# A change to a kernel

A Trainium2 kernel in raw Bass. Each change is traced through the code before it is run; then its result is given, and at the end why.

## The inputs

From the reference program:

~~~python
D_MODEL = 1024
BATCH = 1
SEQ = 256
DEPTH = 2
CHUNK = 64
N_MIXERS = 2
N_A = (DEPTH + 1) // 2
N_B = DEPTH // 2
NORM_EPS = 1e-6
MLA_HEADS = 8
QK_NOPE = 128
QK_ROPE = 64
QK_HEAD = QK_NOPE + QK_ROPE
V_HEAD = 128
Q_LORA = 384
KV_LORA = 256
ROPE_BASE = 10000.0
Q_BLOCK = 128
LRU_WIDTH = D_MODEL
LRU_HEADS = 8
LRU_BLOCK = LRU_WIDTH // LRU_HEADS
CONV_WIDTH = 4
LRU_C = 8.0
DENSE_FF = 2816
N_EXPERTS = 8
TOP_K = 2
EXPERT_FF = 3584
MAX_POS_OFFSET = 8192
kernel_name = "hybrid_mla_rglru_moe_stream_encoder"
~~~

The reference program's inputs, by name, type and shape:

~~~text
x: float32 [1, 256, 1024]
positions: int32 [1, 256]
norm_mix: float32 [2, 1024]
norm_ffn: float32 [2, 1024]
mla_w_in: float32 [1, 1024, 704]
mla_g_qa: float32 [1, 384]
mla_w_qb: float32 [1, 384, 1536]
mla_g_kva: float32 [1, 256]
mla_w_kvb: float32 [1, 256, 2048]
mla_g_qn: float32 [1, 192]
mla_g_kn: float32 [1, 192]
mla_w_o: float32 [1, 1024, 1024]
lru_w_in: float32 [1, 1024, 2048]
lru_b_in: float32 [1, 2048]
lru_conv_w: float32 [1, 4, 1024]
lru_conv_b: float32 [1, 1024]
lru_w_gate_a: float32 [1, 8, 128, 128]
lru_b_gate_a: float32 [1, 8, 128]
lru_w_gate_i: float32 [1, 8, 128, 128]
lru_b_gate_i: float32 [1, 8, 128]
lru_lambda: float32 [1, 1024]
lru_w_out: float32 [1, 1024, 1024]
lru_b_out: float32 [1, 1024]
ffn_w1: float32 [1, 1024, 2816]
ffn_w3: float32 [1, 1024, 2816]
ffn_w2: float32 [1, 2816, 1024]
moe_w_router: float32 [1, 1024, 8]
moe_b_router: float32 [1, 8]
moe_w1: float32 [1, 8, 1024, 3584]
moe_w3: float32 [1, 8, 1024, 3584]
moe_w2: float32 [1, 8, 3584, 1024]
~~~

## The kernel

This version passes the check below. Parts that the changes do not touch are left out, as marked.

~~~python
from contextlib import ExitStack
import numpy as np
import concourse.bass as bass
from concourse import mybir
ALU = mybir.AluOpType
ACT = mybir.ActivationFunctionType
AX = mybir.AxisListType
F32 = mybir.dt.float32
F32R = mybir.dt.float32r
I32 = mybir.dt.int32
U32 = mybir.dt.uint32
P = 128
BANK = 512
# ... lines 14 to 33 left out
        self.nc, self.base, self.at, self.end = nc, base, base, base + size
    def take(self, name, shape, dtype=F32):
        size = 4 * int(np.prod(shape[1:]))
        tensor = self.nc.alloc_sbuf_tensor_at(name, shape, dtype, offset=self.at)
        self.at += (size + 31) // 32 * 32
        assert self.at <= self.end, (name, self.at, self.end)
        return tensor
# ... lines 41 to 47 left out
        self.engine, self.sem, self.count = engine, sem, 0
# ... lines 49 to 53 left out
    def link(self, instruction):
        self.step(instruction)
        self.settle()
def encoder_trunk(nc, x, positions, norm_mix, norm_ffn, mla_w_in, mla_g_qa, mla_w_qb, mla_g_kva,
# ... lines 58 to 61 left out
    _, SEQ, D = x.shape
    TT = SEQ // P
    KD = D // P
# ... lines 65 to 74 left out
    FF = ffn_w1.shape[2]
# ... lines 76 to 89 left out
    U_WO = [add((0, rows_of(w_o, 2 * i, 2))) for i in range(4)]
    N_ATT = len(units)
    FSTEPS = FF // 256
    assert FF == 256 * FSTEPS
    U_F1, U_F3, U_F2 = {}, {}, {}
# ... lines 95 to 131 left out
    N_BODY = len(body_units)
# ... lines 133 to 138 left out
    order = [2, 7, 8, 11, 12, 13, 5, 6, 9, 10, 3, 4, 0, 1]
# ... lines 140 to 155 left out
    res = sbuf.take("residual", [P, TT, D])
    act_both = sbuf.take("act_both", [P, 2, KD * SEQ], F32R)
    act_hi, act_lo = act_both[:, 0, :], act_both[:, 1, :]
    mid = sbuf.skip(18432)
# ... lines 160 to 165 left out
    w_lo = [Region(nc, raw_region.base + i * UNIT * 4, UNIT * 4).take(f"w_lo{i}", [P, UNIT], F32R)
            for i in range(RAW_SLOTS)]
    ident = sbuf.take("ident", [P, P])
# ... lines 169 to 171 left out
    ones = sbuf.take("ones", [P, P])
    before = sbuf.take("before", [P, P])
# ... lines 174 to 177 left out
    sumsq = sbuf.take("sumsq", [P, 8])
    rstd = sbuf.take("rstd", [P, 8])
# ... lines 180 to 189 left out
    def over(base, size):
        return Region(nc, base, size)
    m = over(mid.base, 18432)
    trig = [m.take(f"trig{i}", [P, TT, HALF]) for i in range(4)]
    m = over(mid.base + 8192, 18432 - 8192)
    xn = m.take("x_normed", [P, TT, D])
    m = over(mid.base, 18432)
# ... lines 197 to 199 left out
    junk = m.take("squares", [P, Q_LORA])
    act_junk = m.take("act_squares", [P, Q_LORA])
    krT = m.take("kT_rope", [P, PAIRS, SEQ])
    m = over(mid.base, 18432)
# ... lines 204 to 209 stand in the diff
    lc_hi = m.take("lru_hi", [P, 2, SEQ], F32R)
    lc_lo = m.take("lru_lo", [P, 2, SEQ], F32R)
    homes = [m.at] + [raw_region.base + slot_of(N_PRE - RAW_SLOTS + s) * UNIT * 4 for s in range(KEPT)]
    xc, ra, iu, tm, ly_hi, ly_lo = [], [], [], [], [], []
    for s, home in enumerate(homes):
        m = over(home, UNIT * 4)
        for bufs, name in ((xc, "xb_conv"), (ra, "r_then_a"), (iu, "i_then_y"), (tm, "t_then_mult")):
            bufs.append(m.take(f"{name}{s}", [P, 2, SEQ]))
        ly_hi.append(over(home + 2048, 2048).take(f"lru_y_hi{s}", [P, 2, SEQ], F32R))
        ly_lo.append(over(home + 6144, 2048).take(f"lru_y_lo{s}", [P, 2, SEQ], F32R))
    a_squared = gate = xc
    m = over(mid.base, 18432)
    rx = m.take("router_x", [P, TT, D])
# ... lines 223 to 225 left out
    m = over(mid.base, 18432)
# ... lines 227 to 229 left out
    m = over(hi_region.base + MOE_AHEAD * UNIT * 4, (HI_SLOTS - MOE_AHEAD) * UNIT * 4)
# ... lines 231 to 233 left out
    fetched_x = m.take("fetched_rows", [P, D])
    m = over(mid.base + 18432 - 4096, 4096)
    y_out = m.take("expert_out", [P, D])
    far = over(raw_region.base + ATT_SLOTS * UNIT * 4, (RAW_SLOTS - ATT_SLOTS) * UNIT * 4)
# ... lines 238 to 244 left out
    act_squares = over(far.at, 5120).take("act_key_squares", [P, KV_LORA + HEADS * NOPE])
    qT = far.take("qT_nope", [P, HEADS, SEQ])
    qrT = far.take("qT_rope", [P, HEADS, SEQ])
    squares = over(far.at, 5632).take("key_squares", [P, KV_LORA + 2 * ROPE + HEADS * NOPE])
# ... lines 249 to 265 left out
    R_MIX, R_FFN, R_QA, R_KVA, R_QN, R_KN, R_BIN, R_CW, R_CB, R_BA, R_BI, R_LAM, R_BO, R_GR = (
# ... lines 267 to 280 left out
    normed = nc.dram_tensor("normed_tokens", [SEQ, D], F32, kind="Internal").ap()
    ctx = ExitStack()
    with ctx:
        ps = ctx.enter_context(nc.psum_tensor("ps", [P, 8, BANK], F32))
        def sem(name):
            return ctx.enter_context(nc.semaphore(name))
# ... lines 287 to 289 left out
        unit_used = sem("unit_used")
# ... lines 291 to 297 left out
        sq_act, sq_dve = sem("sq_act"), sem("sq_dve")
        rstd_ready = sem("rstd_ready")
        xn0_ready, xn_ready = sem("xn0_ready"), sem("xn_ready")
        xn_turned = sem("xn_turned")
        act_hi_ready, act_lo_ready = sem("act_hi_ready"), sem("act_lo_ready")
        sum_ready = sem("sum_ready")
        res_ready = sem("res_ready")
# ... lines 305 to 315 left out
        scores_ready, smax_ready, exp_ready = sem("scores_ready"), sem("smax_ready"), sem("exp_ready")
        probs_ready, probs_turned, probsT_ready = (
            sem("probs_ready"), sem("probs_turned"), sem("probsT_ready"))
        pv_ready, o_hi_ready, o_lo_ready = sem("pv_ready"), sem("o_hi_ready"), sem("o_lo_ready")
# ... lines 320 to 325 stand in the diff
        gate_ready, sig_ready, at_ready, v_ready, mult_ready = (
            sem("gate_ready"), sem("sig_ready"), sem("at_ready"), sem("v_ready"), sem("mult_ready"))
        y_ready, y_hi_ready, y_lo_ready = sem("y_ready"), sem("y_hi_ready"), sem("y_lo_ready")
        lam_exp, lam_ready = sem("lam_exp"), sem("lam_ready")
# ... lines 330 to 348 left out
        def experts(engine, body, prologue=None, last=None, extra=None):
            if prologue:
                prologue()
            for p in range(E // GROUP - 1 if last else E // GROUP):
                body(p * GROUP, p * GROUP, 0)
            if last:
                last(E - GROUP, E - GROUP, 0)
# ... lines 356 to 365 left out
        def column(e):
            return slice(e, e + 1) if isinstance(e, int) else bass.ds(e, 1)
        TURNS = sum(w // BANK for _, w in MCOLS)
        IN_BANKS = KD * GROUP * P // BANK
# ... lines 370 to 376 left out
        TURNS_DVE = [("K", 1), ("Q", 0), ("K", 3), ("Q", 1), ("Q", 2), ("Q", 3)]
        TURN_ORDER = [("K", 0), ("K", 1), ("R", 0), ("Q", 0), ("QR", 0), ("K", 2), ("K", 3), ("R", 1), ("Q", 1),
                      ("QR", 1), ("Q", 2), ("QR", 2), ("Q", 3), ("QR", 3)]
# ... lines 380 to 385 stand in the diff
            sp.dma_start(rows[0:R_FFN, :], vectors[0][1]).then_inc(mix_landed, 16)
            for c in range(2):
                for i in range(TT):
                    at = slice(c * BANK, (c + 1) * BANK)
                    sp.dma_start(res[:, i, at], x[0, i * P:(i + 1) * P, at]).then_inc((x_landed, x2_landed)[c], 16)
            for g, parts in enumerate(units):
                if g <= N_ATT:
                    users = [u for u in range(g) if slot_of(u) == slot_of(g)]
                    if users:
                        sp.wait_ge(unit_used, users[-1] + 1)
# ... lines 396 to 403 left out
                else:
                    sp.wait_ge(unit_used, g - RAW_SLOTS + 1)
# ... lines 406 to 409 left out
            def one_pass(base, d, e):
                one = slice(e, e + 1) if isinstance(e, int) else bass.ds(e, 1)
                w1, w3, w2 = (w[0, one] for w in (moe_w1, moe_w3, moe_w2))
                for u, (name, k0, n, c0, w) in enumerate(body_units):
# ... lines 414 to 416 left out
                    if isinstance(base, int) and base + d * N_BODY + u < RAW_SLOTS:
                        sp.wait_ge(unit_used, min(N_PRE + u - RAW_SLOTS + KEPT + 1, N_PRE))
                    else:
                        sp.wait_ge(unit_used, base + (d * N_BODY + N_PRE + u - RAW_SLOTS + 1))
                    sp.dma_start(dst, src.rearrange("o (k p) n -> p (o k) n", p=P)).then_inc(raw_landed[slot], 16)
            def body(n, e, off):
                base = held(sp, n * N_BODY)
# ... lines 424 to 430 left out
        def _(pool):
# ... lines 432 to 435 left out
            def norm(i):
                pool.wait_ge(sq_act, i + 1)
                pool.wait_ge(sq_dve, i + 1)
# ... lines 439 to 441 left out
            pool.affine_select(out=ident[:], in_=ident[:], compare_op=ALU.not_equal, fill=1.0,
                               base=0, pattern=[[-1, P]], channel_multiplier=1).then_inc(const_ready, 1)
# ... lines 444 to 459 left out
            own.step(pool.affine_select(out=before[:], in_=before[:], compare_op=ALU.is_gt, fill=0.0,
                                        base=0, pattern=[[1, P]], channel_multiplier=-1))
# ... lines 462 to 470 left out
            pool.memset(sumsq[:, 7:8], 0.0).then_inc(const_ready, 1)
# ... lines 472 to 474 left out
            pool.tensor_tensor(rstd[:, 2:6], rstd[:, 2:6], minus_half[:, 0:4], ALU.pow).then_inc(lat_rstd, 1)
# ... lines 476 to 495 left out
            pool.wait_ge(res_ready, R_PRE)
            for i in range(TT):
                pool.dma_start(out[0, i * P:(i + 1) * P, :], res[:, i, :]).then_inc(out_sem, 16)
# ... lines 499 to 546 left out
        def _(pe):
            def product(dst, a, b, start, stop):
                pe.matmul(dst, a[0], b[0], start=start, stop=False)
                pe.matmul(dst, a[0], b[1], start=False, stop=False)
                return pe.matmul(dst, a[1], b[0], start=False, stop=stop)
            def parts(pair, *index):
                return tuple(t[index] for t in pair)
            acts = (act_hi, act_lo)
            def token_block(k, i):
                return tuple(t[:, k * SEQ + i * P:k * SEQ + (i + 1) * P] for t in acts)
            def tokens(k):
                return tuple(t[:, k * SEQ:(k + 1) * SEQ] for t in acts)
            def cols_of(g, c0, n):
                return tuple(t[:, c0:c0 + n] for t in split_ap(g))
            def use(g):
                pe.wait_ge(lo_ready, g + 1)
            def warm(n):
                for _ in range(n):
                    pe.transpose(ps[:, 1, 0:P], ident[:], ident[:])
            pe.wait_ge(const_ready, 1)
            warm(5)
            pe.wait_ge(mix_landed, 16)
            pe.transpose(ps[:, 0, 0:R_FFN], rows[0:R_FFN, :], ident[0:R_FFN, 0:R_FFN]).then_inc(rows_turned, 1)
            warm(6)
            def turn_norm(i):
                src = xn if i else res
                if i:
                    pe.wait_ge(xn0_ready, i)
                    pe.wait_ge(xn_ready, i)
                for b in range(KD // 2):
                    if i == 0:
                        pe.wait_ge((x_landed, x2_landed)[b // 2], 16 * TT)
                    for kk in range(2):
                        for t in range(TT):
                            ins = pe.transpose(ps[:, 4 + b, kk * SEQ + t * P:kk * SEQ + (t + 1) * P],
                                               src[:, t, (2 * b + kk) * P:(2 * b + kk + 1) * P], ident[:])
                    ins.then_inc(xn_turned, 1)
            turn_norm(0)
            pe.wait_ge(cols_ready, 1)
            def turn_latents(*chunks):
                for c in chunks:
                    bank, half = lat_place(c)
                    for i in range(TT):
                        ins = pe.transpose(ps[:, bank, half * SEQ + i * P:half * SEQ + (i + 1) * P],
                                           hcat[:, i, c * P:(c + 1) * P], ident[:])
                ins.then_inc(lat_turned, 1)
            w = CAT // 2
            for k, g in enumerate(U_WIN):
                use(g)
                pe.wait_ge(act_lo_ready, k + 1)
                for i, c in ((0, 1), (1, 1), (0, 0), (1, 0)):
                    ins = product(ps[:, 2 * i + c, 0:w], token_block(k, i), cols_of(g, c * w, w), k == 0, k == KD - 1)
# ... lines 599 to 604 left out
                ins.then_inc(unit_used, 1)
                if k == 4:
                    pe.wait_ge(act_lo_ready, KD)
                    pe.wait_ge(vec_landed, 16 * (len(vectors) + 1))
                    pe.transpose(ps[:, 7, 0:P], rows[:], ident[:])
                    pe.matmul(ps[:, 7, P:2 * P], ident[:, R_GR:R_GR + 1].to_broadcast([P, P]), rows[:],
                              start=True, stop=True).then_inc(rows_turned, 1)
            lat = (lat_hi, lat_lo)
            for j, g in enumerate(U_KV):
                use(g)
# ... lines 615 to 630 left out
                ins.then_inc(unit_used, 1)
            def queries(j):
# ... lines 633 to 640 left out
                ins.then_inc(unit_used, 1)
            def turn(kind, p):
                bank = TURN_BANK[kind, p]
# ... lines 644 to 693 left out
            def scores(h):
# ... lines 695 to 699 left out
                bank = (h + 2) % 4
                for i in range(TT):
                    dst = ps[:, bank, i * P:i * P + (i + 1) * P]
# ... lines 703 to 706 left out
                    ins = pe.matmul(ps[:, bank, 2 * i * P:(2 * i + 1) * P], ident[:], mask[:],
                                    start=False, stop=True)
                ins.then_inc(scores_ready, 1)
            def turn_probs(h):
# ... lines 711 to 715 left out
                for j in range(3):
                    ins = pe.transpose(ps[:, 4 + h % 2, j * P:(j + 1) * P], pr[h % 4][:, j * P:(j + 1) * P],
                                       ident[:])
                ins.then_inc(probs_turned, 1)
            def values(h):
# ... lines 721 to 723 left out
                else:
                    pe.wait_ge(kqT_dve, 6)
                    pe.wait_ge(kqT_act, 8)
                pe.matmul(ps[:, 6 + h % 2, 0:SEQ], vt[:, 0, h, :], prT[h % 2][:, 0:SEQ],
# ... lines 728 to 742 stand in the diff
                        a = chunk_parts(kk, i)
                        for c in range(2):
# ... lines 745 to 754 stand in the diff
                    turn_last_queries()
                if h >= 2:
                    turn_probs(h - 2)
                if h >= 3:
# ... lines 759 to 761 left out
            attention_out(0)
            turn_probs(HEADS - 1)
            values(HEADS - 2)
            attention_out(1)
# ... lines 766 to 788 stand in the diff
                if s == 0:
                    pe.wait_ge(res_ready, 4)
                into_residual(U_F2[s], lambda kk, i: (f_hi[:, kk * SEQ + i * P:kk * SEQ + (i + 1) * P],
                                                      f_lo[:, kk * SEQ + i * P:kk * SEQ + (i + 1) * P]),
                              s == 0, s == FSTEPS - 1)
# ... lines 794 to 803 stand in the diff
                    if s:
                        pe.wait_ge(f_b_summed, s)
                    ffn_up(U_F3[s], s, 1)
            turn_norm(2)
            def lru_in(g, bank, counted=True):
                use(g)
                for c in range(2):
                    for k in range(KD):
                        if g == U_X[0] and c == 0:
                            pe.wait_ge(act_lo_ready, 2 * KD + k + 1)
                        ins = product(ps[:, bank, c * SEQ:(c + 1) * SEQ],
                                      cols_of(g, k * 256 + c * P, P), tokens(k), k == 0, k == KD - 1)
                if counted:
                    ins.then_inc(unit_used, 1)
            def lru_out(s):
                pe.wait_ge(y_lo_ready, s + 1)
                into_residual(U_O[s], lambda kk, i: (ly_hi[s][:, kk, i * P:(i + 1) * P], ly_lo[s][:, kk, i * P:(i + 1) * P]),
                              False, s == LSTEPS - 1)
            def lru_gates(s, done, count):
                if s == 0:
                    use(U_GA)
                pe.wait_ge(sig_ready, 4 * s)
                pe.wait_ge(xc_lo_ready, s + 1)
                for a in range(2):
                    for c in range(2):
                        ins = product(ps[:, 6 + a, c * SEQ:(c + 1) * SEQ],
                                      cols_of(U_GA, (a * LRU_HEADS + 2 * s + c) * P, P),
                                      (lc_hi[:, c, :], lc_lo[:, c, :]), True, True)
                ins.then_inc(done, count)
            def bias_rows():
                pe.wait_ge(res_ready, 8)
                for i in range(TT):
                    for k in range(KD):
                        bias = ident[:, R_BO + k:R_BO + k + 1].to_broadcast([P, P])
# ... lines 838 to 846 left out
            pe.wait_ge(act_lo_ready, 2 * KD + 2)
# ... lines 848 to 870 left out
            pe.wait_ge(res_ready, R_PRE)
# ... lines 872 to 903 left out
            def one_pass(bases, d, e, kind):
# ... lines 905 to 907 left out
                first = n + d if isinstance(n, int) else None
                def split(u):
                    pe.wait_ge(lo_ready, u_base + (u0 + u + 1))
                def turn(t):
                    pe.wait_ge(h_ready, t_base + (t0 + t + 1))
                    if t == 0:
                        if first is None:
                            pe.wait_ge(token_ready, held(pe, n + 1))
                        else:
                            pe.wait_ge(token_ready, min(first + 2, E))
# ... lines 918 to 934 left out
                def up(table, t, first_bank):
                    c0, w = MCOLS[t]
                    for j in range(UPS[t]):
# ... lines 938 to 946 left out
                        for k in range(nk):
                            kk = k0 + k
# ... lines 949 to 952 left out
                        ins.then_inc(unit_used, 1)
# ... lines 954 to 962 left out
                def down(t):
                    if t == 0 and not (isinstance(n, int) and n + d == 0):
                        pe.wait_ge(out_ready, h_base + h0)
                    for j in range(DOWNS[t]):
# ... lines 967 to 969 left out
                        last = kind == "last" and u == N_BODY - 1
# ... lines 971 to 977 left out
                        ins.then_inc(unit_used, 1)
# ... lines 979 to 995 left out
            def group(n, e, off, kind):
                bases = pass_bases(pe, n)
                for d in range(GROUP):
                    one_pass(bases, d, e + d, "mid" if d < GROUP - 1 else kind)
            experts(pe, lambda n, e, off: group(n, e, off, "next"), first_tokens,
                    lambda n, e, off: group(n, e, off, "last"),
                    lambda n, e, off: one_pass(pass_bases(pe, n), 0, e, "extra"))
        @block.scalar
        def _(act):
            split = [0]
            def hi(g):
# ... lines 1007 to 1009 left out
                if g >= HI_SLOTS:
                    act.wait_ge(unit_used, g - HI_SLOTS + 1)
                act.activation(w_hi[hi_slot(g)][:, 0:width[g]], raw[slot_of(g)][:, 0:width[g]],
                               ACT.Copy).then_inc(hi_ready, 1)
            def hi_piece(g, q):
                if q == 0:
# ... lines 1016 to 1018 left out
                    act.wait_ge(unit_used, g - HI_SLOTS + 1)
                at = slice(q * BANK, (q + 1) * BANK)
                ins = act.activation(w_hi[hi_slot(g)][:, at], raw[slot_of(g)][:, at], ACT.Copy)
                if q == 3:
                    ins.then_inc(hi_ready, 1)
            def norm_squares(i):
                if i == 0:
# ... lines 1026 to 1032 stand in the diff
                act.activation(xn[:, 0, :], res[:, 0, :], ACT.Copy, scale=rstd[:, 0:1]).then_inc(xn0_ready, 1)
            def norm_hi_block(i, gain, k):
                act.wait_ge(xn_turned, 4 * i + k // 2 + 1)
                act.activation(act_hi[:, k * SEQ:(k + 1) * SEQ], ps[:, 4 + k // 2, k % 2 * SEQ:(k % 2 + 1) * SEQ],
                               ACT.Copy, scale=cols[:, gain + k:gain + k + 1]).then_inc(act_hi_ready, 1)
            def norm_hi(i, gain):
                for k in range(KD):
                    norm_hi_block(i, gain, k)
            act.wait_ge(cols_ready, 1)
            for k in range(4):
                norm_hi_block(0, R_MIX, k)
            hi(0)
            for k in range(4, KD):
                norm_hi_block(0, R_MIX, k)
# ... lines 1047 to 1056 left out
            def take_cat(c, count):
                act.wait_ge(rstd_ready, 1)
                act.wait_ge(cat_done, count)
                w = CAT // 2
                act.activation(hcat[:, 0, c * w:(c + 1) * w], ps[:, c, 0:w], ACT.Copy,
                               scale=rstd[:, 0:1]).then_inc(cat_act, 1)
            def latent_hi(c, turned):
                act.wait_ge(lat_turned, turned)
                bank, half = lat_place(c)
                act.activation(lat_hi[:, c, :], ps[:, bank, half * SEQ:(half + 1) * SEQ], ACT.Copy,
# ... lines 1067 to 1074 left out
            act.activation(act_junk[:, 0:Q_LORA], hcat[:, 0, 0:Q_LORA], ACT.Square,
                           accum_out=sumsq[:, 2:3]).then_inc(cat_sq, 1)
            act.activation(act_squares[:, 0:KV_LORA], hcat[:, 0, Q_LORA:Q_LORA + KV_LORA], ACT.Square,
                           accum_out=sumsq[:, 4:5]).then_inc(cat_sq, 1)
# ... lines 1079 to 1083 left out
            def copy_keys(j):
                act.wait_ge(unit_used, U_KV[j] + 1)
                for c in range(2):
                    src = ps[:, 4 * j + c, :].rearrange("p (h d) -> p h d", h=2)
                    h = 4 * j + 2 * c
                    act.activation(kn[:, 0, h:h + 2, :], src[:, :, 0:NOPE], ACT.Copy,
                                   scale=rstd[:, 4:5]).then_inc(kv0_copied, 1)
            def copy_values(j):
                for c in range(2):
                    src = ps[:, 4 * j + c, :].rearrange("p (h d) -> p h d", h=2)
                    h = 4 * j + 2 * c
                    act.activation(vt[:, 0, h:h + 2, :], src[:, :, NOPE:], ACT.Copy,
                                   scale=rstd[:, 4:5]).then_inc(kv0_copied, 1)
# ... lines 1097 to 1106 left out
            def copy_queries(j):
                act.wait_ge(unit_used, U_Q[j] + 1)
                for i in range(TT):
                    dst = qn[:, i, 2 * j:2 * j + 2, :].rearrange("p h d -> p (h d)")
                    act.activation(dst, ps[:, 2 * j + i, 0:2 * QK_HEAD], ACT.Copy,
                                   scale=rstd[:, 2 + i:3 + i]).then_inc(q_copied, 1)
# ... lines 1113 to 1118 left out
            def turned_copy(kind, p):
                act.wait_ge(kq_turned, TURN_ORDER.index((kind, p)) + 1)
# ... lines 1121 to 1156 left out
            def exps(h):
# ... lines 1158 to 1160 left out
                for i in range(TT):
                    at = slice(i * P, i * P + (i + 1) * P)
# ... lines 1163 to 1170 left out
            def head_hi(h):
                act.wait_ge(pv_ready, h + 1)
                act.activation(act_hi[:, h * SEQ:(h + 1) * SEQ], ps[:, 6 + h % 2, 0:SEQ],
                               ACT.Copy).then_inc(o_hi_ready, 1)
            for h in range(HEADS + 3):
# ... lines 1176 to 1182 left out
                    head_hi(h - 3)
                if h < HEADS:
                    hi_piece(U_WO[h // 4], h % 4)
            hi(U_WO[2])
# ... lines 1187 to 1198 stand in the diff
                act.activation(f_hi[:], f_h[s % 2][:], ACT.Copy).then_inc(f_hi_ready, 1)
            hi(N_ATT + AHEAD - 1)
            hi(N_ATT + AHEAD)
            f_gate(0)
# ... lines 1203 to 1206 left out
            for s in range(1, FSTEPS):
                hi(U_F1[s] + AHEAD)
                f_gate(s)
                hi(U_F1[s] + AHEAD + 1)
                f_split(s)
                hi(U_F1[s] + AHEAD + 2)
            norm_squares(2)
            norm_apply(2)
            norm_hi(2, R_MIX + KD)
            def x_work(s):
                act.wait_ge(unit_used, U_X[s] + 1)
# ... lines 1218 to 1226 left out
            def sigmoids(s):
                if s < LSTEPS - 1:
                    act.wait_ge(gates_done, s + 1)
                else:
                    act.wait_ge(unit_used, U_G[0] + 1)
# ... lines 1232 to 1247 left out
            def gelu(s):
                act.wait_ge(unit_used, U_G[s] + 1)
# ... lines 1250 to 1293 left out
            act.wait_ge(sq_dve, 4)
# ... lines 1295 to 1298 left out
            for i in range(TT):
                act.wait_ge(rx_ready, 2 * (i + 1))
                act.activation(act_hi[:, i * D:(i + 1) * D], rx[:, i, :], ACT.Copy).then_inc(tok_hi_ready, 1)
# ... lines 1302 to 1315 left out
            def one_pass(bases, d, l_base, kind):
                u_base, t_base, v_base, h_base, n = bases
                u0, t0, v0, h0 = d * N_BODY + N_PRE, d * MSTEPS, d * TURNS, d * 2
                first = n + d if isinstance(n, int) else None
                def hi_of(u):
# ... lines 1321 to 1323 left out
                    act.wait_ge(unit_used, u_base + (u0 + u - MOE_AHEAD + 1))
                    act.activation(w_hi[hi_slot(N_PRE + u)][:], raw[slot][:], ACT.Copy).then_inc(hi_ready, 1)
                def silu(t):
                    w = MCOLS[t][1]
                    act.wait_ge(unit_used, u_base + (u0 + M_W1[t, UPS[t] - 1] + 1))
                    act.activation(e_h[:, 0:w], ps[:, 0:w // BANK, :].rearrange("p b n -> p (b n)"),
                                   ACT.Silu).then_inc(silu_ready, 1)
                def turned(t):
                    for b in range(MCOLS[t][1] // BANK):
                        act.wait_ge(h_turned, v_base + (v0 + 2 * t + b + 1))
                        act.activation(hT_hi[:, b * BANK:(b + 1) * BANK], ps[:, 6 + b, :], ACT.Copy).then_inc(hT_hi_ready, 1)
# ... lines 1335 to 1353 left out
                if kind != "last":
                    act.wait_ge(unit_used, u_base + (u0 + N_BODY))
# ... lines 1356 to 1358 left out
                for b in range(2):
                    if kind == "last":
                        act.wait_ge(*((half_summed, 1), (unit_used, u_base + (u0 + N_BODY)))[b])
# ... lines 1362 to 1376 left out
        def _(dve):
# ... lines 1378 to 1395 left out
            def norm_scale(i):
                if i == 0:
                    dve.wait_ge(x_landed, 16 * TT)
                    dve.wait_ge(x2_landed, 16 * TT)
                else:
                    dve.wait_ge(res_ready, 4 * i)
                dve.tensor_tensor_reduce(xn[:, 1, :], res[:, 1, :], res[:, 1, :], 1.0, 0.0, ALU.mult, ALU.add,
                                         sumsq[:, 1:2]).then_inc(sq_dve, 1)
            def norm_apply(i):
                dve.wait_ge(rstd_ready, i + 1)
                dve.tensor_scalar(xn[:, 1, :], res[:, 1, :], rstd[:, 1:2], None, ALU.mult).then_inc(xn_ready, 1)
            def norm_lo_block(i, gain, k):
                dve.wait_ge(act_hi_ready, KD * i + k // 2 * 2 + 2)
                at = slice(k * SEQ, (k + 1) * SEQ)
                dve.scalar_tensor_tensor(out=act_lo[:, at], in0=ps[:, 4 + k // 2, k % 2 * SEQ:(k % 2 + 1) * SEQ],
                                         scalar=cols[:, gain + k:gain + k + 1], in1=act_hi[:, at].bitcast(F32),
                                         op0=ALU.mult, op1=ALU.subtract).then_inc(act_lo_ready, 1)
            def norm_lo(i, gain):
                for k in range(KD):
                    norm_lo_block(i, gain, k)
            dve.wait_ge(rows_turned, 1)
            dve.tensor_copy(cols[:, 0:R_FFN], ps[:, 0, 0:R_FFN]).then_inc(cols_ready, 1)
# ... lines 1418 to 1448 left out
            dve.tensor_copy(cols[:, R_FFN:P], ps[:, 7, R_FFN:P]).then_inc(cols_ready, 2)
            lo(8)
            def take_cat(c):
                if c:
                    dve.wait_ge(cat_done, 2)
                else:
                    dve.wait_ge(unit_used, U_WIN[-1] + 1)
# ... lines 1456 to 1458 left out
            def latent_lo(n):
                c = LAT_ORDER[n]
                bank, half = lat_place(c)
# ... lines 1462 to 1465 left out
            dve.wait_ge(rstd_ready, 1)
# ... lines 1467 to 1471 left out
            dve.tensor_tensor_reduce(junk[:, 0:Q_LORA], hcat[:, 1, 0:Q_LORA], hcat[:, 1, 0:Q_LORA], 1.0, 0.0,
                                     ALU.mult, ALU.add, sumsq[:, 3:4]).then_inc(cat_sq, 1)
            dve.tensor_tensor_reduce(squares[:, 0:KV_LORA], hcat[:, 1, Q_LORA:Q_LORA + KV_LORA],
                                     hcat[:, 1, Q_LORA:Q_LORA + KV_LORA], 1.0, 0.0,
                                     ALU.mult, ALU.add, sumsq[:, 5:6]).then_inc(cat_sq, 1)
# ... lines 1477 to 1510 left out
            def copy_keys(j):
                dve.wait_ge(unit_used, U_KV[j] + 1)
# ... lines 1513 to 1537 left out
            def scale_keys(j):
# ... lines 1539 to 1543 left out
                for i in range(TT):
                    dve.tensor_tensor(kr[:, i, at], krope[:, i].unsqueeze(1).to_broadcast([P, 4, ROPE]),
                                      k_scale[:, i, at].to_broadcast([P, 4, ROPE]), ALU.mult).then_inc(kr_ready, 1)
# ... lines 1547 to 1561 left out
            def turned_copy(kind, p):
                dve.wait_ge(kq_turned, TURN_ORDER.index((kind, p)) + 1)
# ... lines 1564 to 1602 left out
            def normalise(h):
                dve.wait_ge(exp_ready, 2 * h + 2)
                own.link(dve.reciprocal(sinv[:, h, :], ssum[:, h, :]))
                for i in range(TT):
                    at = slice(i * P, i * P + (i + 1) * P)
                    dve.tensor_scalar(pr[h % 4][:, at], pr[h % 4][:, at], sinv[:, h, i:i + 1], None,
                                      ALU.mult).then_inc(probs_ready, 1)
            def head_lo(h):
                dve.wait_ge(o_hi_ready, h + 1)
                at = slice(h * SEQ, (h + 1) * SEQ)
                dve.tensor_tensor(act_lo[:, at], ps[:, 6 + h % 2, 0:SEQ], act_hi[:, at].bitcast(F32),
                                  ALU.subtract).then_inc(o_lo_ready, 1)
            for h in range(HEADS + 3):
# ... lines 1616 to 1622 left out
                    head_lo(h - 3)
                if 4 <= h < HEADS:
                    lo_piece(U_WO[0], h - 4)
                if h == HEADS:
# ... lines 1627 to 1648 stand in the diff
                return dve.tensor_reduce(dst[:].rearrange("p (c t) -> p c t", c=2), both, AX.X, ALU.add)
# ... lines 1650 to 1655 stand in the diff
                fold(f_b, 6).then_inc(f_b_summed, 1)
                dve.wait_ge(f_b_summed, s + 1)
                dve.wait_ge(f_silu, s + 1)
                dve.tensor_tensor(h, h, f_b[:], ALU.mult).then_inc(f_h_ready, 1)
                dve.wait_ge(f_hi_ready, s + 1)
                dve.tensor_tensor(f_lo[:], f_h[s % 2][:], f_hi[:].bitcast(F32), ALU.subtract).then_inc(f_lo_ready, 1)
# ... lines 1662 to 1666 left out
            for k in range(KD):
                r = R_FFN + KD + k
# ... lines 1669 to 1688 left out
            for s in range(1, FSTEPS):
                lo(U_F1[s] + AHEAD)
                sum_a(s)
                lo(U_F1[s] + AHEAD + 1)
# ... lines 1693 to 1699 stand in the diff
            lo(U_F1[FSTEPS - 1] + AHEAD + 2)
            own.link(dve.memset(xpad[:, :, 0:3], 0.0))
            def conv(s):
                dve.wait_ge(xb_ready, 2 * (s + 1))
# ... lines 1704 to 1781 left out
            dve.wait_ge(rstd_ready, 4)
# ... lines 1783 to 1793 left out
            logits, top, diff, ediff, first, second, chosen, weight, idx_f, tmp = rsm
# ... lines 1795 to 1811 left out
            dve.tensor_tensor(chosen[:], first[:], second[:], ALU.add).then_inc(mask_ready, 1)
# ... lines 1813 to 1853 left out
            def one_pass(bases, d, e, off, kind):
                u_base, t_base, v_base, h_base, n = bases
                u0, t0, v0, h0 = d * N_BODY + N_PRE, d * MSTEPS, d * TURNS, d * 2
                first = n + d if isinstance(n, int) else None
# ... lines 1858 to 1862 left out
                def mult(t):
                    w = MCOLS[t][1]
                    dve.wait_ge(unit_used, u_base + (u0 + M_W3[t, UPS[t] - 1] + 1))
# ... lines 1866 to 1943 left out
~~~

## The check

Each version is built for the chip and then run in the instruction-level simulator with its race detector on. The run must end, and the outputs must be finite and agree with the reference within bounds. A version can fail by a data race, a semaphore race, a deadlock, NaN or inf, wrong values, a read of memory that it has not written, or a refusal by the build. The simulator fills memory that was never written with NaN and refuses most reads of bytes that still belong to an earlier tile.

## Change 1, to the kernel above

~~~diff
--- before.py
+++ after.py
@@ -204,6 +204,10 @@
     f_h = [m.take(f"ffn_h{i}", [P, BANK]) for i in range(2)]
     f_hi = m.take("ffn_h_hi", [P, BANK], F32R)
     f_lo = m.take("ffn_h_lo", [P, BANK], F32R)
+    ffn_squares = over(mid.base, 4 * D).take("ffn_row_squares", [P, D])
+    m = over(mid.base + 12288, 4096)
+    diag = m.take("rstd_diagonal", [P, TT, P])
+    rstd_rows = m.take("rstd_rows", [P, SEQ])
     f_b = over(mid.base + 16384, 2048).take("ffn_up", [P, BANK])
     m = over(mid.base, 18432)
     xpad = m.take("xb_padded", [P, 2, SEQ + 4])
@@ -320,6 +324,7 @@
         f_silu, f_h_ready, f_hi_ready, f_lo_ready = (
             sem("f_silu"), sem("f_h_ready"), sem("f_hi_ready"), sem("f_lo_ready"))
         f_a_summed, f_b_summed = sem("f_a_summed"), sem("f_b_summed")
+        f_a_scaled, diag_ready, spread = sem("f_a_scaled"), sem("diag_ready"), sem("spread")
         gates_done = sem("gates_done")
         xb_ready, conv_ready, xc_hi_ready, xc_lo_ready = (
             sem("xb_ready"), sem("conv_ready"), sem("xc_hi_ready"), sem("xc_lo_ready"))
@@ -380,6 +385,7 @@
         TURN_BANK = dict(zip(TURN_ORDER, (0, 1, 2, 3, 0, 1, 2, 3, 0, 4, 5, 1, 6, 7)))
         def lat_place(c):
             return (4, c - KQ) if c >= KQ else (5 + c // 2, c % 2)
+        BY_ROWS, BY_COLUMNS = ((0, 0), (0, 1), (1, 0), (1, 1)), ((0, 0), (1, 0), (0, 1), (1, 1))
         LAT_ORDER = list(range(KQ, LAT)) + list(range(KQ))
         @block.sync
         def _(sp):
@@ -728,15 +734,16 @@
                           start=True, stop=False)
                 pe.matmul(ps[:, 6 + h % 2, P:SEQ], vt[:, 1, h, :], prT[h % 2][:, SEQ:3 * P],
                           start=False, stop=True).then_inc(pv_ready, 1)
-            def into_residual(g, chunk_parts, first, last):
+            def into_residual(g, chunk_parts, first, last, ahead=None):
                 use(g)
                 if last:
-                    for i in range(TT):
-                        for c in range(2):
-                            for kk in range(2):
-                                ins = product(ps[:, 2 * i + c, :], chunk_parts(kk, i),
-                                              cols_of(g, kk * D + c * BANK, BANK), first and kk == 0, kk == 1)
-                            ins.then_inc(unit_used if (i, c) == (TT - 1, 1) else sum_ready, 1)
+                    for i, c in BY_COLUMNS if last == "columns" else BY_ROWS:
+                        if ahead:
+                            ahead(i, c)
+                        for kk in range(2):
+                            ins = product(ps[:, 2 * i + c, :], chunk_parts(kk, i),
+                                          cols_of(g, kk * D + c * BANK, BANK), first and kk == 0, kk == 1)
+                        ins.then_inc(unit_used if (i, c) == (TT - 1, 1) else sum_ready, 1)
                     return
                 for kk in range(2):
                     for i in range(TT):
@@ -745,10 +752,21 @@
                             ins = product(ps[:, 2 * i + c, :], a, cols_of(g, kk * D + c * BANK, BANK),
                                           first and kk == 0, False)
                 ins.then_inc(unit_used, 1)
+            def turn_sum(i, c):
+                pe.wait_ge(res_ready, BY_COLUMNS.index((i, c)) + 1)
+                for k in range(4 * c, 4 * c + 4):
+                    at = k % 2 * SEQ + i * P
+                    ins = pe.transpose(ps[:, 4 + k // 2, at:at + P], res[:, i, k * P:(k + 1) * P], ident[:])
+                    if i == TT - 1 and k % 2:
+                        ins.then_inc(xn_turned, 1)
+            def turn_early(i, c):
+                if c:
+                    turn_sum(i, 0)
             def attention_out(j):
                 pe.wait_ge(exp_ready, 2 * HEADS)
                 pe.wait_ge(o_lo_ready, 2 * j + 2)
-                into_residual(U_WO[j], lambda kk, i: token_block(2 * j + kk, i), j == 0, j == 3)
+                into_residual(U_WO[j], lambda kk, i: token_block(2 * j + kk, i), j == 0,
+                              "columns" if j == 3 else False, turn_early)
             for h in range(HEADS):
                 scores(h)
                 if h == 2:
@@ -766,23 +784,43 @@
             values(HEADS - 1)
             attention_out(2)
             attention_out(3)
-            turn_norm(1)
+            def ffn_term(g, which, c, k):
+                bank = 4 + 2 * which + c
+                w = cols_of(g, k * 256 + c * P, P)
+                def whole():
+                    return pe.matmul(ps[:, bank, :].rearrange("p (j t) -> p j t", j=2), w[0],
+                                     act_both[:, :, k * SEQ:(k + 1) * SEQ], start=k == 0, stop=k == KD - 1)
+                if k == 0:
+                    whole()
+                ins = pe.matmul(ps[:, bank, 0:SEQ], w[1], act_hi[:, k * SEQ:(k + 1) * SEQ], start=False, stop=False)
+                return whole() if k else ins
+            def ffn_first():
+                use(U_F1[0])
+                turn_sum(0, 1)
+                for c in range(2):
+                    for k in range(4):
+                        pe.wait_ge(act_lo_ready, KD + max(k + 1, 2 * (c + 1)))
+                        ffn_term(U_F1[0], 0, c, k)
+                    if c == 0:
+                        turn_sum(1, 1)
+                for c in range(2):
+                    for k in range(4, KD):
+                        pe.wait_ge(act_lo_ready, KD + k + 1)
+                        ins = ffn_term(U_F1[0], 0, c, k)
+                ins.then_inc(unit_used, 1)
+            def spread_rstd():
+                pe.wait_ge(diag_ready, TT)
+                pe.wait_ge(res_ready, 2 * TT)
+                for i in range(TT):
+                    ins = pe.matmul(ps[:, 0, i * P:(i + 1) * P], ones[:], diag[:, i, :], start=True, stop=True)
+                ins.then_inc(spread, 1)
             def ffn_up(g, s, which):
                 use(g)
                 for c in range(2):
-                    bank = 4 + 2 * which + c
                     for k in range(KD):
-                        if s == 0 and which == 0 and c == 0:
-                            pe.wait_ge(act_lo_ready, KD + k + 1)
-                        w = cols_of(g, k * 256 + c * P, P)
-                        def whole():
-                            return pe.matmul(ps[:, bank, :].rearrange("p (j t) -> p j t", j=2), w[0],
-                                             act_both[:, :, k * SEQ:(k + 1) * SEQ], start=k == 0, stop=k == KD - 1)
-                        if k == 0:
-                            whole()
-                        pe.matmul(ps[:, bank, 0:SEQ], w[1], act_hi[:, k * SEQ:(k + 1) * SEQ], start=False, stop=False)
-                        if k:
-                            ins = whole()
+                        ins = ffn_term(g, which, c, k)
+                    if s == 0 and c == 0:
+                        spread_rstd()
                 ins.then_inc(unit_used, 1)
             def ffn_down(s):
                 pe.wait_ge(f_lo_ready, s + 1)
@@ -794,10 +832,10 @@
             for s in range(FSTEPS + 1):
                 if s < FSTEPS:
                     if s == 0:
-                        pe.wait_ge(act_lo_ready, KD + 2)
+                        ffn_first()
                     else:
                         pe.wait_ge(f_a_summed, s)
-                    ffn_up(U_F1[s], s, 0)
+                        ffn_up(U_F1[s], s, 0)
                 if s:
                     ffn_down(s - 1)
                 if s < FSTEPS:
@@ -1026,7 +1064,7 @@
                     act.wait_ge(x_landed, 16 * TT)
                     act.wait_ge(x2_landed, 16 * TT)
                 else:
-                    act.wait_ge(res_ready, 4 * i - 2)
+                    act.wait_ge(res_ready, 3 if i == 1 else 4 * i - 2)
                 act.activation(xn[:, 0, :], res[:, 0, :], ACT.Square, accum_out=sumsq[:, 0:1]).then_inc(sq_act, 1)
             def norm_apply(i):
                 act.wait_ge(rstd_ready, i + 1)
@@ -1187,12 +1225,14 @@
             hi(U_WO[3])
             for g in range(N_ATT, N_ATT + 3):
                 hi(g)
+            for k in range(4):
+                norm_hi_block(1, R_FFN, k)
             norm_squares(1)
-            norm_apply(1)
+            for k in range(4, KD):
+                norm_hi_block(1, R_FFN, k)
             hi(N_ATT + 3)
-            norm_hi(1, R_FFN)
             def f_gate(s):
-                act.wait_ge(f_a_summed, s + 1)
+                act.wait_ge(f_a_scaled, s + 1)
                 act.activation(f_h[s % 2][:], f_h[s % 2][:], ACT.Silu).then_inc(f_silu, 1)
             def f_split(s):
                 act.wait_ge(f_h_ready, s + 1)
@@ -1627,22 +1667,36 @@
                     lo(U_WO[1])
             for g in U_WO[2:]:
                 lo(g)
-            def add_residual(last_unit, n):
-                for i in range(TT):
-                    for c in range(2):
-                        if (i, c) == (TT - 1, 1):
-                            dve.wait_ge(unit_used, last_unit + 1)
-                        else:
-                            dve.wait_ge(sum_ready, 3 * n + 2 * i + c + 1)
-                        at = slice(c * BANK, (c + 1) * BANK)
-                        dve.tensor_tensor(res[:, i, at], res[:, i, at], ps[:, 2 * i + c, :], ALU.add).then_inc(res_ready, 1)
+            def add_part(last_unit, n, i, c, order=BY_ROWS, scaled=False):
+                if (i, c) == (TT - 1, 1):
+                    dve.wait_ge(unit_used, last_unit + 1)
+                else:
+                    dve.wait_ge(sum_ready, 3 * n + order.index((i, c)) + 1)
+                at = slice(c * BANK, (c + 1) * BANK)
+                if scaled:
+                    dve.scalar_tensor_tensor(out=res[:, i, at], in0=ps[:, 2 * i + c, :], scalar=rstd[:, i:i + 1],
+                                             in1=res[:, i, at], op0=ALU.mult, op1=ALU.add).then_inc(res_ready, 1)
+                else:
+                    dve.tensor_tensor(res[:, i, at], res[:, i, at], ps[:, 2 * i + c, :], ALU.add).then_inc(res_ready, 1)
+            def add_residual(last_unit, n, scaled=False):
+                for i, c in BY_ROWS:
+                    add_part(last_unit, n, i, c, scaled=scaled)
             for g in range(N_ATT, N_ATT + 3):
                 lo(g)
-            add_residual(U_WO[-1], 0)
-            norm_scale(1)
-            norm_apply(1)
-            norm_lo(1, R_FFN)
+            for i, c in BY_COLUMNS[:3]:
+                add_part(U_WO[-1], 0, i, c, BY_COLUMNS)
+            for k in range(2):
+                norm_lo_block(1, R_FFN, k)
+            add_part(U_WO[-1], 0, 1, 1, BY_COLUMNS)
+            for k in range(2, KD):
+                norm_lo_block(1, R_FFN, k)
+            dve.wait_ge(res_ready, 4)
+            dve.tensor_tensor_reduce(ffn_squares[:], res[:, 1, :], res[:, 1, :], 1.0, 0.0, ALU.mult, ALU.add,
+                                     sumsq[:, 1:2]).then_inc(sq_dve, 1)
             lo(N_ATT + 3)
+            dve.wait_ge(rstd_ready, 2)
+            for i in range(TT):
+                dve.tensor_scalar(diag[:, i, :], ident[:], rstd[:, i:i + 1], None, ALU.mult).then_inc(diag_ready, 1)
             lo(N_ATT + 4)
             def fold(dst, bank):
                 both = ps[:, bank:bank + 2, :].rearrange("p c (j t) -> p c t j", j=2)
@@ -1650,6 +1704,13 @@
             def sum_a(s):
                 dve.wait_ge(unit_used, U_F1[s] + 1)
                 fold(f_h[s % 2], 4).then_inc(f_a_summed, 1)
+                if s == 0:
+                    dve.wait_ge(spread, 1)
+                    own.link(dve.tensor_copy(rstd_rows[:], ps[:, 0, 0:SEQ]))
+                dve.wait_ge(f_a_summed, s + 1)
+                h = f_h[s % 2][:].rearrange("p (c t) -> p c t", c=2)
+                dve.tensor_tensor(h, h, rstd_rows[:].unsqueeze(1).to_broadcast([P, 2, SEQ]),
+                                  ALU.mult).then_inc(f_a_scaled, 1)
             def f_mult(s):
                 h = f_h[s % 2][:]
                 dve.wait_ge(unit_used, U_F3[s] + 1)
@@ -1693,7 +1754,7 @@
                 f_mult(s)
                 if s < FSTEPS - 1:
                     lo(U_F1[s] + AHEAD + 2)
-            add_residual(U_F2[FSTEPS - 1], 1)
+            add_residual(U_F2[FSTEPS - 1], 1, scaled=True)
             norm_scale(2)
             norm_apply(2)
             norm_lo(2, R_MIX + KD)
~~~

### Trace

1. Hunks in order.
- Buffers: `ffn_squares` at mid+0 (4096 B); `diag` (1024 B) and `rstd_rows` (1024 B) from mid+12288.
- Semaphores `f_a_scaled`, `diag_ready`, `spread`; orders `BY_ROWS`, `BY_COLUMNS`.
- `into_residual`: order chosen by `last`, with an `ahead` hook; banks 0-3; `sum_ready`, `unit_used`.
- `turn_sum`, `turn_early`: transposes of `res` into banks 4-7; `res_ready`, `xn_turned`.
- `turn_norm(1)` leaves PE; `ffn_term`, `ffn_first`, `spread_rstd` arrive; banks 4-7 and 0.
- PE's FFN loop calls `ffn_first()` at s = 0.
- ACT `norm_squares(1)` waits `res_ready` 3.
- ACT: `norm_apply(1)` removed, blocks 0-3 before the squares, blocks 4-7 after; `f_gate` waits `f_a_scaled`.
- DVE: `add_part` by columns; `norm_scale(1)` and `norm_apply(1)` removed; squares and diagonals written out.
- `sum_a` copies `rstd_rows` and multiplies; the last FFN `add_residual` is scaled.

2. Arithmetic. The row factor r is taken off the FFN input. The gate half is multiplied by `rstd_rows` before Silu, the up half is left bare, and `add_part(..., scaled=True)` multiplies the down product by `rstd[:, i:i + 1]`. Silu(r·a)·b times r equals the normalised form, since down is linear. `spread_rstd` uses ones.T @ diag, so column t holds r of token t on every partition. The values are the intended ones.

3. Do the `sum_ready` numbers agree? PE order is (0,0),(1,0),(0,1),(1,1); the first three raise `sum_ready` to 1, 2, 3 and the last raises `unit_used`. DVE waits `order.index((i, c)) + 1` = 1, 2, 3 and then `U_WO[-1] + 1`. For the FFN, `last` is True, so BY_ROWS on both sides, waits 4, 5, 6. These agree.

4. Can the interleaving at attention's end stall? Before product (0,1) PE waits `res_ready` 1 and transposes blocks 0-3 of token tile 0; before (1,1) it waits 2 and turns tile 1, raising `xn_turned` from 4 to 5 and 6. ACT blocks 0-3 need 5, 5, 6, 6. DVE, after three adds, runs lo blocks 0, 1 on `act_hi_ready` KD+2, then the (1,1) add. PE's product (1,1) waits on none of that. `ffn_first` then needs `res_ready` 3, `act_lo_ready` KD+2 to KD+4, and `turn_sum(1, 1)` needs 4, which the (1,1) add gives before lo block 2. `xn_turned` reaches 7 and 8; ACT has passed `norm_squares(1)` on `res_ready` 3 by then. No cycle here.

5. Banks 4 and 5 hold turned blocks 0-3 and become gate accumulators. The wait is `KD + max(k + 1, 2 * (c + 1))`: bank 4 starts at KD+2, after both lo blocks that read it; bank 5 at KD+4. A lo block follows its pair of hi blocks by `act_hi_ready`, so ACT's reads of the bank are over too. The groups opened in 4 and 5 stay in separate banks, so one `start` cannot clear the other's written bits, as the Trainium skill's PSUM page requires.

6. Is `act_hi` overwritten early? Blocks 0-3 are read by `attention_out(0)` and `(1)`, issued before the transposes that raise `xn_turned` to 5; the TensorE page says matmuls complete in program order. Blocks 4-7 need counts 7 and 8, raised after `attention_out(3)`. Closed.

7. Bank 0 for `spread`: `pe.wait_ge(res_ready, 2 * TT)` puts it after the add that reads bank 0. DVE reads it in `sum_a(0)`; the first `ffn_down` waits `f_lo_ready` 1, which follows. `ones` is written by Pool; its set-up lines are partly left out, while `diag_ready` sits behind Pool's later `rstd_ready`. `ffn_squares` may overlap `f_h`; DVE's `rstd_ready` 2 wait passes through Pool's wait for `sq_dve` 2, ordering it before the fold. `scalar_tensor_tensor` has one PSUM tensor, which is legal.

8. `rstd[:, 0:2]` must last until the scaled adds. Pool's next norm waits `sq_act` 3 and `sq_dve` 3, and the latter comes from `norm_scale(2)`, which waits `res_ready` 8. All four scaled adds precede it.

9. The removed blocks: which counts went with them? ACT's `norm_apply(1)` held `.then_inc(xn0_ready, 1)`, and DVE's held `.then_inc(xn_ready, 1)`. Their waiter is in `turn_norm`, which the diff leaves as it was: `if i:` then `pe.wait_ge(xn0_ready, i)` and `pe.wait_ge(xn_ready, i)`. `turn_norm(1)` is gone, but `turn_norm(2)` is still called after the FFN loop, and waits for 2 on both.

10. Who supplies 2? In the old kernel `norm_apply(1)` made 1 and `norm_apply(2)` made 2. Could an apply for norm 0, in left-out lines, add one? `turn_norm(0)` reads `res` (`src = xn if i else res`), and `take_cat` applies rstd itself with `scale=rstd[:, 0:1]`. Moreover, if such an increment existed, the old `turn_norm(1)`, waiting for 1, would have passed before `xn` of norm 1 was written, a race in a kernel that passes. So the old count was 1 after norm 1, and is now 0 there.

11. The end. ACT runs `norm_squares(2)`, `norm_apply(2)`: `xn0_ready` = 1. DVE likewise: `xn_ready` = 1. PE stands at `xn0_ready` >= 2. ACT then enters `norm_hi(2, ...)` and waits `xn_turned` 9, with the count at 8; DVE's `norm_lo(2, ...)` waits `act_hi_ready` 2·KD+2. Norm 3 lies behind this point on each engine and cannot raise the counts. Every engine involved waits for ever.

12. Weighing. Steps 3 to 8 show no earlier race or wrong value, with `ones` closed only as far as printed. The stop at `turn_norm(2)` is certain on every schedule, since two increments vanished and the absolute wait remained. The forecast is a hang after the FFN, in the second mixer's norm.

Verdict before the run: it deadlocks (chance of passing: 3 in 100).

### Result

The version deadlocked.

~~~text
DeadlockException: Deadlock detected!
simulate(): machine quiescent with 23 timeline(s) still parked — deadlock:
  core 0 I-10065: parked on SemWait { wait: SyncWait { sync_type: semaphore, id: 132, ant_name: Some("xn_turned"), wait_mode: sem_ge_imm, wait_value: Some(9), wait_reg: None }, receive_overhead_ns: 8 }
  core 0 I-12442: parked on SemWait { wait: SyncWait { sync_type: semaphore, id: 133, ant_name: Some("act_hi_ready"), wait_mode: sem_ge_imm, wait_value: Some(18), wait_reg: None }, receive_overhead_ns: 7 }
[cut]
~~~

## Trying a fix

Steps 9 to 11 found it. `xn_turned` 9 and `act_hi_ready` 18 are the waits predicted behind `turn_norm(2)`; the cut message does not show PE's own. A repair must lower both waits to the one remaining increment; restored applies would undo the change.

~~~diff
--- before.py
+++ after.py
@@ -578,6 +578,6 @@
                 src = xn if i else res
                 if i:
-                    pe.wait_ge(xn0_ready, i)
-                    pe.wait_ge(xn_ready, i)
+                    pe.wait_ge(xn0_ready, i - 1)
+                    pe.wait_ge(xn_ready, i - 1)
                 for b in range(KD // 2):
                     if i == 0:
~~~

`turn_norm` is called only with 0 and 2 in the printed lines, so each wait becomes 1, which only `norm_apply(2)` on its engine supplies; both halves of `xn` are still awaited. `xn_turned` stands at 8 and rises to 12, so the counts of norm 2 hold. The remaining risk is a left-out waiter on these semaphores or a later fault that the hang hid, perhaps in the reuse of the diagonal's bytes. Both look unlikely. Chance of passing: 88 in 100.

The patched version passed the check.

The run passes with both waits at 1, so the patch cures the hang on every path that the check exercised; it was not run on a chip. It adds no order and gives up no part of the change. One claim is too strong: "must lower both waits". Letting `norm_apply(2)` raise its semaphore by 2 on each engine, as `.then_inc(cols_ready, 2)` does elsewhere, would also meet the old waits without restoring the applies of norm 1.

## Why change 1 failed

The deciding rule is in the code: an absolute wait must not exceed the increments that can reach it. Before the change, each round of `norm_apply` on its engine supplied one increment before the next `turn_norm`, which kept the round's index a valid threshold. The hang guide in the Trainium skill names unsatisfiable semaphore waits as a cause of hangs, so a chip would be expected to hang too (not run).

The trace in hindsight. The verdict was right, and steps 9 to 11 decided it. Step 10 inferred the absence of a norm 0 increment from the old kernel's pass, since lines are left out; the pass with waits of 1 bears the inference out in the same way, since such an increment would have let `turn_norm(2)` read `xn` with nothing to order that read after the write in `norm_apply(2)`, which is a data race.

Step 7 rested partly on Pool's left-out set-up lines. Its "may overlap" can be made firm: `f_h` is taken first after `m = over(mid.base, 18432)`, so `ffn_squares` covers the same 4096 bytes. The patched version's pass meets the simulator's check of both and settles nothing about the chip.

To carry over. When a change removes instructions that increment semaphores, list those semaphores and recount every remaining wait on them whose threshold counts the removed increments.
